# A change to a kernel

A Trainium2 kernel in Tile. Each change is traced through the code before it is run; then its result is given, and at the end why.

## The inputs

From the reference program:

~~~python
D_MODEL = 1024
BATCH = 1
SEQ = 1024
DEPTH = 1
DEC_BATCH = 8
DEC_SEQ = 4
PAST_LEN = 8192
PAGE_SIZE = 128
M_HEADS = 16
M_HEAD_DIM = 64
M_INNER = M_HEADS * M_HEAD_DIM
M_GROUPS = 4
M_STATE = 128
M_CONV = 4
M_CONV_DIM = M_INNER + 2 * M_GROUPS * M_STATE
M_CHUNK = 64
M_DT_MIN = 0.001
M_DT_MAX = 0.1
H_HEADS = 8
H_KEY = 128
H_VAL = 128
H_QK = H_HEADS * H_KEY
H_INNER = H_HEADS * H_VAL
H_CHUNK = 32
D_FF = 2816
ALPHA = (2.0 * DEPTH) ** 0.25
BETA = (8.0 * DEPTH) ** -0.25
EPS = 1e-5
F32 = jnp.float32
_IN_SIZES = (M_INNER, M_CONV_DIM, M_HEADS, H_QK, H_QK, H_INNER, H_INNER, D_MODEL, D_MODEL)
IN_COLS = sum(_IN_SIZES)
kernel_name = 'hybrid_ssd_hgrn2_macaron_deepnorm_step'
_first_inputs = setup_inputs
_narrow_inputs = setup_inputs
~~~

The reference program's inputs, by name, type and shape:

~~~text
x_prompt: float32 [1, 1024, 1024]
x_sample: float32 [8, 4, 1024]
state_conv: float32 [1, 8, 3, 2048]
state_ssm: float32 [1, 8, 16, 64, 128]
state_hgrn: float32 [1, 8, 8, 128, 128]
ffn1_w_gate: float32 [1, 1024, 2816]
ffn1_w_up: float32 [1, 1024, 2816]
ffn1_w_down: float32 [1, 2816, 1024]
ln1_g: float32 [1, 1024]
ln1_b: float32 [1, 1024]
w_in: float32 [1, 1024, 9232]
conv_w: float32 [1, 4, 2048]
conv_b: float32 [1, 2048]
dt_bias: float32 [1, 16]
a_log: float32 [1, 16]
d_skip: float32 [1, 16]
m_norm_w: float32 [1, 1024]
w_m_out: float32 [1, 1024, 1024]
hgrn_lb_param: float32 [2, 1024]
h_norm_w: float32 [1, 1024]
w_h_out: float32 [1, 1024, 1024]
w_o: float32 [1, 1024, 1024]
ln2_g: float32 [1, 1024]
ln2_b: float32 [1, 1024]
ffn2_w_gate: float32 [1, 1024, 2816]
ffn2_w_up: float32 [1, 1024, 2816]
ffn2_w_down: float32 [1, 2816, 1024]
ln3_g: float32 [1, 1024]
ln3_b: float32 [1, 1024]
~~~

## The kernel

This version passes the check below. Parts that the changes do not touch are left out, as marked.

~~~python
from collections import deque
from contextlib import ExitStack
import numpy as np
import concourse.bacc as bacc
import concourse.bass as bass
import concourse.tile as tile
from concourse import mybir
from concourse.bass_utils import run_bass_kernel_spmd
F32 = mybir.dt.float32
F32R = mybir.dt.float32r
U32 = mybir.dt.uint32
I32 = mybir.dt.int32
AF = mybir.ActivationFunctionType
ALU = mybir.AluOpType
P = 128
T = 1056
NT = 1024
CH = [(0, 384), (384, 384), (768, 288)]
# ... lines 19 to 24 stand in the diff
C_ID, C_TRI, C_ONE, C_MEAN, C_BD, C_SM, C_SB, C_SEL, C_SC, C_MK, C_END = 0, 128, 256, 384, 512, 640, 768, 896, 904, 1576, 1832
N_GATE_H, N_GATE_S = 4, 1
B_HGRN, B_SSD = 6.0, 7.7
def block_offset(b):
    c = 2 if b == 8 else b // 3
    return c, b * 128 - CH[c][0]
def shape_constants():
# ... lines 32 to 46 left out
    c[:, C_SC:C_SC + 672] = r
    m = np.arange(256)
    c[:, C_MK:C_END] = m % 32 // 4 == m // 32
    return c
def body(tc, I, O):
    nc = tc.nc
    V, A, G, PE = nc.vector, nc.scalar, nc.gpsimd, nc.tensor
# ... lines 54 to 68 stand in the diff
        ident = cst[:, C_ID:C_ID + P]
        tri = cst[:, C_TRI:C_TRI + P]
        ones = cst[:, C_ONE:C_ONE + P]
        omean = cst[:, C_MEAN:C_MEAN + P]
        one_col = cst[:, C_ONE:C_ONE + 1]
        mean_col = cst[:, C_MEAN:C_MEAN + 1]
        bd64 = cst[:, C_BD:C_BD + P]
        sm = cst[:, C_SM:C_SM + P]
        sb = cst[:, C_SB:C_SB + P]
        sel = cst[:, C_SEL:C_SEL + 8]
        identr = const.tile([P, P], F32R, name="identr")
        A.copy(identr, ident)
        vt = const.tile([P, 144], F32, name="vt")
        vh = const.tile([P, 144], F32, name="vh")
# ... lines 83 to 98 stand in the diff
            A.copy(dst_h, src)
            V.tensor_tensor(dst_l, src, dst_h.bitcast(F32), op=ALU.subtract)
        def load_half(srcs):
            w = raw_pool.tile([P, 544], F32, name="wraw", tag="wraw")
            n = 0
            for s, off, tot in srcs:
                if len(s.shape) == 2:
                    dma(w[:, 0:s.shape[1]], s)
                    n = s.shape[1]
                else:
                    k, f = s.shape[1], s.shape[2]
                    dma(w[:, 0:k * tot].rearrange("p (k f) -> p k f", f=tot)[:, :, off:off + f], s)
                    n = k * tot
            return w[:, 0:n]
        def split_half(w):
            n = w.shape[1]
            h = wgt_pool.tile([P, 544], F32R, name="wh", tag="wh")
            l = wgt_pool.tile([P, 544], F32R, name="wl", tag="wl")
            split(h[:, 0:n], l[:, 0:n], w)
            return h, l
        def load_cols(w, col):
            wr = w.rearrange("(k p) f -> p k f", p=P)
            return [load_half([(wr[:, 4 * i:4 * i + 4, col:col + P], 0, P)]) for i in range(2)]
        def split_cols(raws):
            hs = [split_half(r) for r in raws]
            return lambda k: tuple(t[:, (k % 4) * P:(k % 4 + 1) * P] for t in hs[k // 4])
        def col_unit(w, col):
            return split_cols(load_cols(w, col))
        def row_halves(w, t):
            return [split_half(load_half([(w[t * P:(t + 1) * P, 512 * i:512 * i + 512], 0, 512)])) for i in range(2)]
        def row_unit(w, t):
            hs = row_halves(w, t)
            return lambda m: tuple(x[:, (m % 4) * P:(m % 4 + 1) * P] for x in hs[m // 4])
        def acc3(ps, wgt, mov, first, last):
            PE.matmul(ps, lhsT=wgt[0], rhs=mov[0], start=first, stop=False)
            PE.matmul(ps, lhsT=wgt[0], rhs=mov[1], start=False, stop=False)
            PE.matmul(ps, lhsT=wgt[1], rhs=mov[0], start=False, stop=last)
# ... lines 136 to 142 stand in the diff
            for i, (off, n) in enumerate(spans(c)):
                for k, src in enumerate(srcs):
                    PE.matmul(ps[:n, i:i + 1], lhsT=src[:, off:off + n], rhs=col, start=k == 0, stop=k == len(srcs) - 1)
        def small(n):
            return tiny.tile([P, 4], F32, name=n, tag="tiny")
        def affine_sums(ps, c, a, b):
            v = small("v")
            if c == 2:
                G.memset(v, 1.0)
# ... lines 152 to 156 left out
        def rsqrt(v):
# ... lines 158 to 160 left out
            for _ in range(3):
                V.tensor_tensor(t, y, y, op=ALU.mult)
                V.scalar_tensor_tensor(t, t, -0.5, v, op0=ALU.mult, op1=ALU.mult)
                V.scalar_tensor_tensor(y, t, 1.5, y, op0=ALU.add, op1=ALU.mult)
            return y
        def spread(ps, y, c):
# ... lines 167 to 172 stand in the diff
            while queue and queue[0][0] <= 0:
                queue.popleft()[1]()
        def flush():
            while queue:
                queue.popleft()[1]()
        def add_feature(lp, sums, c, m):
            w = CH[c][1]
            if m == 0:
                sums[c] = lp.tile([P, 384], F32, name="tot", tag="tot", bufs=3)[:, 0:w]
            elif m == 1:
                G.tensor_tensor(sums[c], RES[c][:, 0, :], RES[c][:, 1, :], op=ALU.add)
            else:
                G.tensor_tensor(sums[c], sums[c], RES[c][:, m, :], op=ALU.add)
        def layer_norm(c, lp, tot, g, b, eps, residual, costs):
            w = CH[c][1]
            r = RES[c]
            st = {}
            def center():
                ps = bank(both=True)
                PE.matmul(ps[:, 0:w], lhsT=omean, rhs=tot, start=True, stop=True)
                odd = lp.tile([P, 384], F32, name="odd", tag="tot", bufs=3)[:, 0:w]
                for k in range(8):
                    V.tensor_tensor(r[:, k, :], r[:, k, :], ps[:, 0:w], op=ALU.subtract)
                    d = (tot, odd)[k % 2]
                    q = d if k < 2 else lp.tile([P, 384], F32, name="sq", tag="sq", bufs=3)[:, 0:w]
                    A.activation(q, r[:, k, :], AF.Square)
                    if k >= 2:
                        (V, G)[k % 2].tensor_tensor(d, d, q, op=ALU.add)
                st["sq"] = [tot, odd]
            def stats():
                ps = bank(both=True)
                token_sums(ps, st["sq"], mean_col, c)
                st["r"] = rsqrt(affine_sums(ps, c, 1.0, eps))
            def output():
                ps = bank(both=True)
                spread(ps, st["r"], c)
# ... lines 209 to 304 stand in the diff
            place[key + (c,)] = n_long[0] % 22
            t = pre[key + (c,)] = dst()
            if key[0] == "q":
                A.copy(t[:, 0:w], ps)
            elif key[0] == "f":
                A.activation(t[:, 0:w], ps, AF.Tanh, scale=-0.5)
            else:
                a = scratch()[:, 0:w]
                A.activation(a, ps, AF.Tanh, scale=0.5)
                V.scalar_tensor_tensor(t[:, 0:w], a, 1.0, ps, op0=ALU.add, op1=ALU.mult)
        n_long = [0]
# ... lines 316 to 341 stand in the diff
                    dma(rows[o:o + nr, 0:P], I[nm])
                dma(rows[0:64, P:2 * P], I["conv_w"])
                ps = bank(both=True)
                transpose(ps[:, 0:80], rows[0:80, 0:P], ident[:80, :80])
# ... lines 346 to 363 stand in the diff
        ymd = dram.tile([P, 8, T], F32, name="ymd")
        gates = [dram.tile([P, 8, T], F32, name=f"gate{i}") for i in range(2)]
        win = I["w_in"].rearrange("(k p) f -> p k f", p=P)
        long_pool = pool("long", 1, stack=early)
        with ExitStack() as st:
            wp = pool("mixw", 1, side="right", stack=st)
            cp = pool("mixc", 1, side="right", stack=st)
            def slot(n):
                return wp.tile([P, 384], F32, name=n, tag="w", bufs=16)
# ... lines 373 to 377 left out
            jobs, done, later = deque(), set(), []
# ... lines 379 to 388 left out
            def run_part():
                prepare(0)
                load(1)
                tag, _, _, parts, _, unit = jobs[0]
                cost, fn = parts.popleft()
# ... lines 394 to 403 left out
            def after(n, fn):
                later.append((state["tick"] + n, fn))
# ... lines 406 to 420 left out
            def proj_part(c, fn):
                def part(unit):
                    ps = bank()[:, 0:CH[c][1]]
                    project(ps, unit, c)
                    fn(c, ps)
# ... lines 426 to 428 left out
            def add_gate(i, m):
                def fn(c, ps):
                    o, w = CH[c]
                    s = slot("gate")[:, 0:w]
                    A.activation(s, ps, AF.Tanh, scale=0.5)
                    dma(gates[i][:, m, o:o + w], s)
# ... lines 435 to 456 left out
            def conv_part(ft):
                def fn(c, ps):
                    U = cp.tile([P, 388], F32, name="U", tag="U", bufs=2)
# ... lines 460 to 466 left out
                    else:
                        A.copy(U[:, 3:259], ps[:, 0:256])
                        us = U[:, 259:315].rearrange("p (b t) -> p b t", t=7)
# ... lines 470 to 475 left out
                    acc = slot("cacc")
# ... lines 477 to 484 left out
                    th = slot("th")
# ... lines 486 to 497 left out
            with ExitStack() as st2:
# ... lines 499 to 524 left out
                def add_v(j):
                    n = 272 if j == 0 else 256
                    def load_v():
                        hs = []
                        for i in range(4):
                            ks = slice(2 * i, 2 * i + 2)
                            s = [(win[:, ks, V0 + 256 * j:V0 + 256 * j + 256], 0, n)]
                            if j == 0:
                                s.append((win[:, ks, DT0:DT0 + 16], 256, n))
                            hs.append(load_half(s))
                        return hs
                    def part(b):
                        def fn(hs):
                            c, off = block_offset(b)
                            m = 32 if b == 8 else P
                            if b % 3 == 0:
                                vtile[j, c] = hp.tile([P, 3, 256], F32, name="v", tag="v", bufs=5)
# ... lines 542 to 548 stand in the diff
                                A.copy(v3[0:32], ps[0:32, 0:256])
                                A.copy(v3[64:96], ps[0:32, 0:256])
                                V.tensor_tensor(v3[32:64], ps[0:32, 0:256], v3[0:32].bitcast(F32), op=ALU.subtract)
                            if j == 0:
                                V.tensor_copy(dtr[:m, b, :], ps[:m, 256:272])
                        return 2.6, fn
                    add_job(("v", j), load_v, lambda rs: [split_half(r) for r in rs], [part(b) for b in range(9)])
                def add_head(h):
                    for key, base in (("f", F0), ("q", Q0), ("og", OG0)):
# ... lines 558 to 560 left out
                lft, hst, S = {}, {}, {}
# ... lines 562 to 571 left out
                def chunk_start(h, c):
# ... lines 573 to 585 left out
                    d3 = ex[:, 18:18 + nb]
# ... lines 587 to 613 left out
                def chunk_operands(h, c, m6, d6, cc):
# ... lines 615 to 617 left out
                    kd, qd, qe, ke, kq, d3, dsm = hst[h, c]
# ... lines 619 to 633 left out
                def head_block(h, b):
                    c, off = block_offset(b)
# ... lines 636 to 641 left out
                    kd, qd, qe, ke, kq, d3, dsm = hst[h, c]
                    o, ss = hst[h, c, "o"], hst[h, c, "ss"]
                    hs = slice((h % 2) * P, (h % 2 + 1) * P)
                    n = 32 if b == 8 else P
                    bs = slice(off, off + n)
# ... lines 647 to 651 left out
                    def prompt_block():
                        p1 = bank(True)
# ... lines 654 to 704 left out
                        def update(kt, b0, m, s0):
                            vx = wp.tile([P, 384], F32R, name="vx", tag="w", bufs=16)[0:96, 0:m * P].rearrange("p (b v) -> p b v", v=P)
                            G.tensor_tensor(vx, vstack[h // 2][:, hs].bitcast(F32).unsqueeze(1).to_broadcast([96, m, P]),
                                            sel[0:96, b0:b0 + m].unsqueeze(2).to_broadcast([96, m, P]), op=ALU.mult)
                            def third():
                                p5 = bank(True)
                                PE.matmul(p5[:, 0:m * P], lhsT=kt, rhs=vx.rearrange("p b v -> p (b v)"), start=True, stop=True)
                                for i in range(m):
                                    V.scalar_tensor_tensor(s0[:, i, :], s0[:, i, :], dsm[:, b0 + i:b0 + i + 1],
                                                           p5[:, i * P:(i + 1) * P], op0=ALU.mult, op1=ALU.add)
                                dma(O["new_hgrn_sample"][b0:b0 + m, h].rearrange("b k v -> k b v"), s0)
                            after(1, third)
# ... lines 717 to 731 left out
                            V.scalar_tensor_tensor(y, ps[:, 0:w], vh[:, HNW + h:HNW + h + 1], pre["og", h, c][:, 0:w],
                                                   op0=ALU.mult, op1=ALU.mult)
# ... lines 734 to 828 left out
            with ExitStack() as st2:
# ... lines 830 to 849 left out
                def group_block(g, b):
# ... lines 851 to 887 left out
                    def second():
# ... lines 889 to 896 left out
                        for j in range(2):
                            for s in range(2):
                                hh = 2 * j + s
# ... lines 900 to 933 left out
                    def sample(b0, n, j, shared):
# ... lines 935 to 943 left out
                        def first():
# ... lines 945 to 950 left out
                        def second():
# ... lines 952 to 957 left out
                            tmp = block([3, 4], "ytmp")[:, 0:n, :]
# ... lines 959 to 972 left out
                    def norm():
                        sq = slot("sq")[:, 0:w]
                        s2 = slot("s2")[:, 0:w]
# ... lines 976 to 1003 left out
                def conv_out(q):
# ... lines 1005 to 1007 left out
                    for i in range(2):
                        nv = slot("nv")
                        A.copy(nv[0:27, 0:256], ps[0:27, 256 * i:256 * i + 256])
                        cs = slice(512 * q + 256 * i, 512 * q + 256 * i + 256)
# ... lines 1012 to 1020 left out
                for g in range(4):
# ... lines 1022 to 1025 left out
                    for b in range(9):
# ... lines 1027 to 1030 left out
                        if b < 8:
                            extra.append(lambda: decay_start(g, b + 1))
                        elif g < 3:
                            extra.append(lambda: decay_start(g + 1, 0))
                        stage(B_SSD, extra)
                for _ in range(10):
                    stage(B_SSD)
                while jobs:
# ... lines 1039 to 1048 stand in the diff
                def op_slot():
                    while True:
                        t = op.tile([P, 384], F32R, name="op", tag="op")
                        n_op[0] += 1
                        if n_op[0] - 1 not in late:
                            return t
                def operand(src, w, half=False):
# ... lines 1056 to 1063 left out
                def branch(c, i, yd, wname):
# ... lines 1065 to 1067 left out
                        t = yin_pool.tile([P, 384], F32, name="yin", tag="yin")[:, 0:w]
                        dma(t, yd[:, k, o:o + w])
                        mov.append(operand(t, w))
                    for m in range(8):
# ... lines 1072 to 1074 left out
                        ps = bank(both=True)[:, 0:w]
                        for k in range(8):
                            acc3(ps, u(k), mov[k], k == 0, k == 7)
                        r = RES[c][:, m, :]
                        if i == 1:
                            V.scalar_tensor_tensor(r, g, 1.0, ps, op0=ALU.add, op1=ALU.mult)
                        else:
                            V.scalar_tensor_tensor(g, g, 1.0, ps, op0=ALU.add, op1=ALU.mult)
# ... lines 1083 to 1093 stand in the diff
                        for k in range(8):
                            acc3(ps, u(k), mov[k], k == 0, k == 7)
# ... lines 1096 to 1109 stand in the diff
            dma(gb[:, 1, :], I["ln3_b"].partition_broadcast(P))
            def finish(c, terms):
                for b in BLKS[c]:
                    n, off = 32 if b == 8 else 128, block_offset(b)[1]
                    cols = slice(CH[c][0] + off, CH[c][0] + off + n)
                    y = fp.tile([P, 1024], F32, name="yout", tag="yout", bufs=3)
                    stt = tiny.tile([P, 16], F32, name="stt", tag="stt", bufs=3)
# ... lines 1117 to 1133 left out
                    for q in range(2):
                        qs = slice(512 * q, 512 * q + 512)
                        if b == 8 and q == 0:
                            V.scalar_tensor_tensor(y[:n, qs], pss[q][:n, :], stt[:n, 12:13], gb[:n, 0, qs], op0=ALU.subtract, op1=ALU.mult)
                            V.scalar_tensor_tensor(y[:n, qs], y[:n, qs], rstd, gb[:n, 1, qs], op0=ALU.mult, op1=ALU.add)
                        else:
                            A.activation(y[:n, qs], pss[q][:n, :], AF.Identity, scale=rstd, bias=stt[:n, 14:15])
                            V.tensor_tensor(y[:n, qs], y[:n, qs], gb[:n, 0, qs], op=ALU.mult)
                            (V if b == 8 else G).tensor_tensor(y[:n, qs], y[:n, qs], gb[:n, 1, qs], op=ALU.add)
                        if b == 8:
# ... lines 1144 to 1150 stand in the diff
    "new_conv_prompt": ((3, 2048), (1, 1, 3, 2048)),
    "new_ssm_prompt": ((16, 64, 128), (1, 1, 16, 64, 128)),
    "new_hgrn_prompt": ((8, 128, 128), (1, 1, 8, 128, 128)),
    "new_conv_sample": ((24, 2048), (1, 8, 3, 2048)),
# ... lines 1155 to 1170 left out
def kernel(**inputs):
    nc = bacc.Bacc("TRN2", target_bir_lowering=False, num_devices=1)
    arrays = host_arrays(inputs)
    I = {k: nc.dram_tensor(f"in_{k}", v.shape, mybir.dt.from_np(v.dtype), kind="ExternalInput").ap()
# ... lines 1175 to 1180 left out
~~~

## The check

Each version is built for the chip and then run in the instruction-level simulator with its race detector on. The run must end, and the outputs must be finite and agree with the reference within bounds. A version can fail by a data race, a semaphore race, a deadlock, NaN or inf, wrong values, a read of memory that it has not written, or a refusal by the build. The simulator fills memory that was never written with NaN and refuses most reads of bytes that still belong to an earlier tile. Tile gives a tile its slot at its first write; tiles of one tag take their slots in the order in which the code first writes them, while other ready work may be reordered; a deadlock over slots is found when the kernel is built.

## Change 1, to the kernel above

~~~diff
--- before.py
+++ after.py
@@ -19,6 +19,11 @@
 BLKS = [[0, 1, 2], [3, 4, 5], [6, 7, 8]]
 SG = [(0, 3), (3, 3), (6, 2)]
 DFF_T = 22
+NI = 264
+FIRST = (1, 2, 6, 5, 7, 3, 4)
+STEADY = (1, 6, 2, 5, 7, 3, 4)
+COMBO = {1: "11", 2: "21", 3: "22", 4: "t4", 5: "t1", 6: "t2", 7: "t3"}
+AHEAD = 4
 ALPHA = 2.0 ** 0.25
 EPS = 1e-5
 Z0, X0, DT0, Q0, F0, V0, OG0, GM0, GH0 = 0, 1024, 3072, 3088, 4112, 5136, 6160, 7184, 8208
@@ -54,15 +59,20 @@
     dma = nc.sync.dma_start
     with ExitStack() as ctx:
         def pool(name, bufs=1, stack=ctx, **k):
-            return stack.enter_context(tc.tile_pool(name=name, bufs=bufs, **k))
+            return stack.enter_context(tc.tile_pool(name=name, bufs=bufs, reuse_waits="tile", **k))
         const = pool("const")
         tiny = pool("tiny", 12)
-        act_pool = pool("act")
+        act_pool = pool("act", 16)
         raw_pool = pool("raw", 6)
         wgt_pool = pool("wgt", 6)
-        yin_pool = pool("yin", 2)
-        dense = pool("dense", 3, space=bass.MemoryType.PSUM)
-        mixps = pool("mixps", 5, space=bass.MemoryType.PSUM)
+        banks = {}
+        bank_stack = [ExitStack()]
+        def open_banks(up):
+            bank_stack[0].close()
+            bank_stack[0] = ctx.enter_context(ExitStack())
+            banks.clear()
+            for n, bufs in (("su", 3), ("aux", 2)) if up else (("dense", 3), ("mixps", 5)):
+                banks[n] = pool(n, bufs, stack=bank_stack[0], space=bass.MemoryType.PSUM)
         dram = pool("dram", space=bass.MemoryType.DRAM)
         cst = const.tile([P, C_SC], F32, name="cst")
         dma(cst[:, 0:P], I["consts"][:, 0:P])
@@ -83,16 +93,22 @@
         RES = []
         def residual_tiles(rp):
             RES[:] = [rp.tile([P, 8, w], F32, name=f"res{c}") for c, (_, w) in enumerate(CH)]
-        XH = [act_pool.tile([P, 8, w], F32R, name=f"xh{c}") for c, (_, w) in enumerate(CH)]
-        XL = [act_pool.tile([P, 8, w], F32R, name=f"xl{c}") for c, (_, w) in enumerate(CH)]
+        def wide(name, dt=F32R):
+            return act_pool.tile([P, T], dt, name=name, tag="a")
+        XH, XL = [], []
+        def xcols(c, k):
+            o, w = CH[c]
+            return XH[k][:, o:o + w], XL[k][:, o:o + w]
         flip = [0]
         def bank(mixer=False, both=False):
+            if "aux" in banks:
+                return banks["aux"].tile([P, 512], F32, name="px", tag="px")
             if both:
                 flip[0] += 1
                 mixer = flip[0] % 8 > 2
             if mixer:
-                return mixps.tile([P, 512], F32, name="pm", tag="pm")
-            return dense.tile([P, 512], F32, name="pd", tag="pd")
+                return banks["mixps"].tile([P, 512], F32, name="pm", tag="pm")
+            return banks["dense"].tile([P, 512], F32, name="pd", tag="pd")
         def transpose(out, src, unit):
             PE.transpose(out, src, unit)
         def split(dst_h, dst_l, src):
@@ -136,7 +152,7 @@
         def project(ps, unit, c):
             w = CH[c][1]
             for k in range(8):
-                acc3(ps[:, 0:w], unit(k), (XH[c][:, k, :], XL[c][:, k, :]), k == 0, k == 7)
+                acc3(ps[:, 0:w], unit(k), xcols(c, k), k == 0, k == 7)
         def spans(c):
             return [(0, P), (P, P), (2 * P, CH[c][1] - 2 * P)]
         def token_sums(ps, srcs, col, c):
@@ -167,6 +183,7 @@
             for i, (off, n) in enumerate(spans(c)):
                 transpose(ps[:, off:off + n], y[:n, i:i + 1].to_broadcast([n, P]), ident[:n, :n])
         queue = deque()
+        normed = set()
         def tick(cost):
             if queue:
                 queue[0][0] -= cost
@@ -209,96 +226,210 @@
                 for k in range(8):
                     rk, gk, bk = r[:, k, :], vt[:, g + k:g + k + 1], vt[:, b + k:b + k + 1]
                     V.scalar_tensor_tensor(rk, rk, gk, ps[:, 0:w], op0=ALU.mult, op1=ALU.mult)
-                    hi, lo = XH[c][:, k, :], XL[c][:, k, :]
+                    if residual is not None:
+                        A.activation(rk, rk, AF.Identity, bias=bk)
+                        if k % 4 == 3:
+                            o = CH[c][0]
+                            dma(residual[:, k - 3:k + 1, o:o + w], r[:, k - 3:k + 1, :])
+                        continue
+                    hi, lo = xcols(c, k)
                     if k % 4 == 0:
                         A.activation(hi, rk, AF.Identity, bias=bk)
                         V.scalar_tensor_tensor(lo, rk, bk, hi.bitcast(F32), op0=ALU.add, op1=ALU.subtract)
-                        if residual:
-                            G.tensor_scalar(rk, rk, bk, None, op0=ALU.add)
                     else:
                         A.activation(rk, rk, AF.Identity, bias=bk)
                         A.copy(hi, rk)
                         G.tensor_tensor(lo, rk, hi.bitcast(F32), op=ALU.subtract)
-            for cost, fn in zip(costs, (center, stats, output)):
+            normed.discard(c)
+            def finished():
+                output()
+                normed.add(c)
+            for cost, fn in zip(costs, (center, stats, finished)):
                 queue.append([cost, fn])
-        N_LAST = 2
-        HEAD0 = [("f", 0), ("q", 0), ("f", 1), ("q", 1), ("og", 0), ("og", 1), ("f", 2), ("q", 2), ("og", 2)]
-        LN1_COST = [(3, 9, 6), (3, 9, 6), (3, 9, 6)]
+        TAIL = 4
+        HEAD0 = [(key, c) for c in range(3) for key in ("f", "q", "og")]
+        LN1_COST = [(2, 6, 4), (2, 6, 4), (2, 7, 5)]
         LN2_COST = [(3, 6, 6), (5, 10, 6), (1, 7, 3)]
-        def ffn(fp, wg, wu, wd, after, each=None, before=None, then=None, finish=None):
-            hid = {}
-            def up(t, cs=(0, 1, 2), before=None):
-                if before:
-                    wr = wg.rearrange("(k p) f -> p k f", p=P)
-                    hs = []
-                    for q in range(2):
-                        before(0, [q])
-                        hs.append(split_half(load_half([(wr[:, 4 * q:4 * q + 4, 0:P], 0, P)])))
-                    dma(cst[:, P:C_SC], I["consts"][:, P:C_SC])
-                    ug = lambda k: tuple(x[:, (k % 4) * P:(k % 4 + 1) * P] for x in hs[k // 4])
+        hidd = dram.tile([P, DFF_T, T], F32, name="hidd")
+        xd = [dram.tile([P, 8, T], F32, name=f"xd{i}") for i in range(2)]
+        def combo_tiles(alloc):
+            return {COMBO[m]: (alloc(f"ch{m}"), alloc(f"cl{m}")) for m in STEADY}
+        def act_combos():
+            x = combo_tiles(lambda n: act_pool.tile([P, 4, NI], F32R, name=n, tag="a"))
+            pair = [act_pool.tile([P, 2, 2, NI], F32, name=f"blk{i}", tag="a") for i in range(2)]
+            return x, pair
+        def build_combos(x, src, tmp, r):
+            ks = slice(2 * r, 2 * r + 2)
+            b11, b12, b21, b22 = src
+            d1, d3, d4, d2 = tmp
+            def half(n, v):
+                def go():
+                    hi, lo = x[n]
+                    split(hi[:, ks, :], lo[:, ks, :], v)
+                return go
+            def diff(eng, d, a, b):
+                return lambda: eng.tensor_tensor(d, a, b, op=ALU.subtract)
+            return [half("11", b11), half("21", b21), diff(V, d1, b12, b11), diff(G, d3, b22, b12), half("22", b22),
+                    diff(V, d2, b22, d1), half("t2", d2), half("t1", d1), half("t3", d3), diff(V, d4, b21, d2), half("t4", d4)]
+        def reload_combos(x, pair, store, i):
+            def loads(r):
+                def go():
+                    for kp in range(2):
+                        for s in range(2):
+                            o = (2 * i + s) * NI
+                            dma(pair[kp][:, s], store[:, 4 * kp + 2 * r:4 * kp + 2 * r + 2, o:o + NI])
+                return go
+            src = [pair[0][:, 0], pair[0][:, 1], pair[1][:, 0], pair[1][:, 1]]
+            out = []
+            for r in range(2):
+                out += [loads(r)] + build_combos(x, src, src, r)
+            return out
+        def up_phase(evp, wg, wu, XC, steps, between):
+            prods = [(s, m) for s, st in enumerate(steps) for m in (FIRST if s == 0 else STEADY)]
+            W = [dict() for _ in steps]
+            views = [w.rearrange("(k p) f -> p k f", p=P) for w in (wg, wu)]
+            sil, acc = {}, {}
+            def quarter(s, kp, ph):
+                if (kp, ph) not in W[s]:
+                    kind, t, _ = steps[s]
+                    col = (t + ph) * P
+                    W[s][kp, ph] = load_half([(views[kind][:, 4 * kp:4 * kp + 4, col:col + P], 0, P)])
+                return W[s][kp, ph]
+            def add(s, n, a, b, op):
+                t = W[s][n] = evp.tile([P, 512], F32, name="ws", tag="ws", bufs=4)
+                G.tensor_tensor(t, a, b, op=op)
+            def sums(s, m):
+                if m == 6:
+                    add(s, "s1", quarter(s, 0, 1), quarter(s, 1, 1), ALU.add)
+                    add(s, "s2", W[s]["s1"], quarter(s, 0, 0), ALU.subtract)
+                elif m == 7:
+                    add(s, "s3", quarter(s, 0, 0), quarter(s, 0, 1), ALU.subtract)
+                elif m == 3:
+                    add(s, "s4", quarter(s, 1, 0), W[s]["s2"], ALU.subtract)
+            def loads(s, m):
+                for q in {1: [(0, 0)], 6: [(0, 1), (1, 1)], 2: [(1, 0)]}.get(m, []):
+                    quarter(s, *q)
+            def halves(s, m):
+                src = {1: (0, 0), 2: (1, 0), 3: "s4", 4: (1, 1), 5: "s1", 6: "s2", 7: "s3"}[m]
+                W[s]["w", m] = split_half(W[s][src])
+            at = [0, 0, 0]
+            def advance(n):
+                for i, (fn, d) in enumerate(((loads, AHEAD + 6), (sums, AHEAD + 2), (halves, AHEAD))):
+                    while at[i] < min(n + d, len(prods)):
+                        fn(*prods[at[i]])
+                        at[i] += 1
+            def part(n):
+                return evp.tile([P, 2, NI], F32, name=n, tag="part", bufs=4)
+            def result(s, ph, tau, base, ps, ins):
+                kind, t, _ = steps[s]
+                ni = len(ins)
+                if kind == 0:
+                    g = sil[t, ph, tau, ins[0]] = evp.tile([P, 2, NI], F32, name="sil", tag="sil", bufs=5)
+                    g = g[:, 0:ni]
+                    if base is None:
+                        A.activation(g, ps, AF.Silu)
+                    else:
+                        V.tensor_tensor(g, base, ps, op=ALU.add)
+                        A.activation(g, g, AF.Silu)
                 else:
-                    ug = col_unit(wg, t * P)
-                uu = col_unit(wu, t * P)
-                if t not in hid:
-                    hid[t] = tuple(fp.tile([P, T], F32R, name=n, tag=n, bufs=3) for n in ("hh", "hl"))
-                hh, hl = hid[t]
+                    h = evp.tile([P, 2, NI], F32, name="hid", tag="hid", bufs=4)[:, 0:ni]
+                    g = sil.pop((t, ph, tau, ins[0]))[:, 0:ni]
+                    if base is None:
+                        V.tensor_tensor(h, ps, g, op=ALU.mult)
+                    else:
+                        V.tensor_tensor(h, base, ps, op=ALU.add)
+                        V.tensor_tensor(h, h, g, op=ALU.mult)
+                    o = hidd[:, t + ph, :].rearrange("p (i s c) -> p i s c", i=2, s=2)
+                    dma(o[:, ins[0]:ins[0] + ni, tau, :], h)
+            for n, (s, m) in enumerate(prods):
+                advance(n)
+                ins = steps[s][2]
+                ni = len(ins)
+                if m in (1, 6, 5, 7):
+                    acc[m] = banks["su"].tile([P, 2, 512], F32, name="ps", tag="ps")
+                ps = acc[{2: 1, 3: 5, 4: 7}.get(m, m)]
+                wh, wl = W[s].pop(("w", m))
+                for j, i in enumerate(ins):
+                    xh, xl = XC[i][COMBO[m]]
+                    o = ps[:, j, 0:NI]
+                    for k in range(4):
+                        f = m in (1, 6, 5, 7) and k == 0
+                        ws = slice(k * P, (k + 1) * P)
+                        more = m in (2, 3, 4)
+                        for q, (w, x) in enumerate(((wh, xh), (wh, xl), (wl, xh))):
+                            PE.matmul(o, lhsT=w[:, ws], rhs=x[:, k, :], start=f and q == 0, stop=k == 3 and q == 2,
+                                      skip_group_check=more)
+                v = ps[:, 0:ni, 0:NI]
+                if m == 1:
+                    acc["s1"] = part("s1")[:, 0:ni]
+                    A.copy(acc["s1"], v)
+                elif m == 6:
+                    acc["p"] = part("pp")[:, 0:ni]
+                    V.tensor_tensor(acc["p"], acc["s1"], v, op=ALU.add)
+                elif m == 2:
+                    result(s, 0, 0, None, v, ins)
+                elif m == 5:
+                    acc["q"] = part("qq")[:, 0:ni]
+                    V.tensor_tensor(acc["q"], acc["p"], v, op=ALU.add)
+                elif m == 7:
+                    result(s, 1, 1, acc["q"], v, ins)
+                elif m == 3:
+                    result(s, 0, 1, acc["p"], v, ins)
+                else:
+                    result(s, 1, 0, acc["p"], v, ins)
+                between(n, ni)
+        STEPS = [(k, t, (i,)) for i, ts in ((0, (0, 2)), (1, (0, 2))) for t in ts for k in range(2)]
+        STEPS += [(k, t, (0, 1)) for t in range(4, DFF_T, 2) for k in range(2)]
+        def run_jobs(jobs, n):
+            for _ in range(min(n, len(jobs))):
+                jobs.popleft()()
+        hid = {}
+        def load_hid(hst, f, alloc):
+            hh, hl = hid[f] = alloc("hh"), alloc("hl")
+            for i in range(2):
+                h = slice(528 * i, 528 * i + 528)
+                t = hst.tile([P, 528], F32, name="hst", tag="hst", bufs=3)
+                dma(t, hidd[:, f, h])
+                split(hh[:, h], hl[:, h], t)
+        def load_res(store):
+            for k in range(8):
+                for c, (o, w) in enumerate(CH):
+                    dma(RES[c][:, k, :], store[:, k, o:o + w])
+        def down_half(ts, us, half, cs, each=None):
+            for m in range(4 * half, 4 * half + 4):
                 for c in cs:
-                    if before and c:
-                        before(c)
-                    if c == 2 and t == 0:
-                        flush()
-                    o, w = CH[c]
-                    pg, pu = bank(both=True), bank(both=True)
-                    project(pg, ug, c)
-                    s = fp.tile([P, 384], F32, name="sil", tag="sil")[:, 0:w]
-                    A.activation(s, pg[:, 0:w], AF.Silu)
-                    tick(w * 0.0102)
-                    project(pu, uu, c)
-                    V.tensor_tensor(s, pu[:, 0:w], s, op=ALU.mult)
-                    split(hh[:, o:o + w], hl[:, o:o + w], s)
-                    tick(w * 0.0102)
-            def down(ts, cs=None):
-                us = [row_unit(wd, t) for t in ts]
-                def part(m, c):
                     o, w = CH[c]
                     ps = bank(both=True)[:, 0:w]
                     for i, t in enumerate(ts):
                         hh, hl = hid[t]
-                        acc3(ps, us[i](m), (hh[:, o:o + w], hl[:, o:o + w]), i == 0, i == len(ts) - 1)
+                        u = tuple(x[:, (m % 4) * P:(m % 4 + 1) * P] for x in us[i])
+                        acc3(ps, u, (hh[:, o:o + w], hl[:, o:o + w]), i == 0, i == len(ts) - 1)
                     r = RES[c][:, m, :]
                     if ts[0] == 0:
                         V.scalar_tensor_tensor(r, r, 2 * ALPHA, ps, op0=ALU.mult, op1=ALU.add)
                     else:
                         V.tensor_tensor(r, r, ps, op=ALU.add)
+                    if each:
+                        each(c, m)
                     tick(len(ts) * w * 0.00128)
-                for m in range(8):
-                    for c in cs or range(3):
-                        part(m, c)
-                        if cs and each:
-                            each(c, m)
-            n = DFF_T - N_LAST
-            up(0, before=before)
-            up(1)
-            if then:
-                then()
-            for t in range(0, n, 2):
-                if t + 2 < n:
-                    up(t + 2)
-                down((t, t + 1))
-                if t + 3 < n:
-                    up(t + 3)
-            for c in range(3):
-                for t in range(n, DFF_T):
-                    up(t, [c])
-                ts = tuple(range(n, DFF_T))
-                if finish:
-                    finish(c, [hid[t] + (row_halves(wd, t),) for t in ts])
-                else:
-                    down(ts, [c])
-                    after(c)
+        def row_half(w, t, i):
+            return split_half(load_half([(w[t * P:(t + 1) * P, 512 * i:512 * i + 512], 0, 512)]))
+        def down_start(hst, wd):
+            for f in range(3):
+                load_hid(hst, f, wide)
+            return [row_half(wd, f, 0) for f in range(3)]
+        def down_main(hst, wd, us):
+            for g in range(0, DFF_T - TAIL, 3):
+                ts = (g, g + 1, g + 2)
+                us2 = [row_half(wd, f, 1) for f in ts]
+                down_half(ts, us, 0, range(3))
+                if g + 3 < DFF_T - TAIL:
+                    for f in range(g + 3, g + 6):
+                        load_hid(hst, f, wide)
+                    us = [row_half(wd, f, 0) for f in range(g + 3, g + 6)]
+                down_half(ts, us2, 1, range(3))
         LN1G, LN1B, LN2G, LN2B, CB, MNW, HNW, LB, CW = 0, 8, 16, 24, 32, 48, 56, 64, 80
         early = ctx.enter_context(ExitStack())
-        early_pool = pool("early", 1, stack=early)
         pre, place = {}, {}
         def keep(key, c, ps, dst, scratch):
             w = CH[c][1]
@@ -316,26 +447,36 @@
         def early_slot():
             n_long[0] += 1
             return early_pool.tile([P, 384], F32, name="e", tag="e", bufs=9)
+        open_banks(True)
+        xc0, pair = act_combos()
         with ExitStack() as st:
-            residual_tiles(pool("res1", side="right", stack=st))
-            fp = pool("ffn1", 4, side="right", stack=st)
-            lp = pool("ln1", 2, side="right", stack=st)
-            def load_x(c, qs=(0, 1)):
-                for b, q in [(b, q) for q in qs for b in BLKS[c]]:
-                    n = 128 if b < 8 else 32
-                    off = block_offset(b)[1]
-                    src = I["x_prompt"][b * P:(b + 1) * P, :] if b < 8 else I["x_sample"]
-                    xt = raw_pool.tile([P, 544], F32, name="xt", tag="wraw")
-                    dma(xt[:n, 0:512], src[:, 512 * q:512 * q + 512])
-                    ps = bank(both=True)
-                    for f in range(4):
-                        transpose(ps[:, f * n:(f + 1) * n], xt[:n, f * P:(f + 1) * P], ident[:n, :n])
-                    ks, ts = slice(4 * q, 4 * q + 4), slice(off, off + n)
-                    hi, lo = XH[c][:, ks, ts], XL[c][:, ks, ts]
-                    split(hi, lo, ps[:, 0:4 * n].rearrange("p (f t) -> p f t", f=4))
-                    G.tensor_tensor(RES[c][:, ks, ts], hi.bitcast(F32), lo.bitcast(F32), op=ALU.add)
+            evp = pool("ev1", 1, stack=st)
+            x32_stack = st.enter_context(ExitStack())
+            x32_pool = pool("x32", side="right", stack=x32_stack)
+            X32 = [x32_pool.tile([P, 8, 2 * NI], F32, name=f"x32{i}") for i in range(2)]
+            turn = [0]
+            def load_block(b, q):
+                n = 128 if b < 8 else 32
+                src = I["x_prompt"][b * P:(b + 1) * P, :] if b < 8 else I["x_sample"]
+                xt = raw_pool.tile([P, 544], F32, name="xt", tag="wraw")
+                dma(xt[:n, 0:512], src[:, 512 * q:512 * q + 512])
+                ps = bank()
+                for f in range(4):
+                    transpose(ps[:, f * n:(f + 1) * n], xt[:n, f * P:(f + 1) * P], ident[:n, :n])
+                pv = ps[:, 0:4 * n].rearrange("p (f t) -> p f t", f=4)
+                for i in range(2):
+                    lo, hi = max(b * P, 528 * i), min(b * P + n, 528 * i + 528)
+                    if lo < hi:
+                        turn[0] += 1
+                        d, s = X32[i][:, 4 * q:4 * q + 4, lo - 528 * i:hi - 528 * i], pv[:, :, lo - b * P:hi - b * P]
+                        if turn[0] % 2:
+                            A.copy(d, s)
+                        else:
+                            V.tensor_copy(d, s)
+            def store_x(i, q):
+                dma(xd[0][:, 4 * q:4 * q + 4, 528 * i:528 * i + 528], X32[i][:, 4 * q:4 * q + 4, :])
             def load_rows():
-                rows = fp.tile([P, 256], F32, name="rows", tag="sil")
+                rows = evp.tile([P, 256], F32, name="rows", tag="part", bufs=4)
                 for i, (nm, nr) in enumerate([("ln1_g", 8), ("ln1_b", 8), ("ln2_g", 8), ("ln2_b", 8), ("conv_b", 16),
                                               ("m_norm_w", 8), ("h_norm_w", 8), ("hgrn_lb_param", 16)]):
                     o = [0, 8, 16, 24, 32, 48, 56, 64][i]
@@ -346,18 +487,62 @@
                 transpose(ps[:, 80:144], rows[0:64, P:2 * P], ident[:64, :64])
                 A.copy(vt, ps[:, 0:144])
                 V.tensor_scalar(vh, vt, 0.5, None, op0=ALU.mult)
+            for bs in ((0, 1, 2), (3, 4)):
+                for q in range(2):
+                    for b in bs:
+                        load_block(b, q)
+            def block_views(i, r):
+                return [X32[i][:, 4 * kp + 2 * r:4 * kp + 2 * r + 2, s * NI:(s + 1) * NI] for kp in range(2) for s in range(2)]
+            tmp = [pair[0][:, 0], pair[0][:, 1], pair[1][:, 0], pair[1][:, 1]]
+            first = [build_combos(xc0, block_views(0, r), tmp, r) for r in range(2)]
+            for fns in (first[0][0:2], first[1][0:2], first[0][2:], first[1][2:]):
+                for fn in fns:
+                    fn()
+            jobs = deque()
+            jobs.extend([lambda q=q: store_x(0, q) for q in range(2)])
+            jobs.append(lambda: dma(cst[:, P:C_SC], I["consts"][:, P:C_SC]))
+            for b in range(5, 9):
+                jobs.extend([lambda b=b, q=q: load_block(b, q) for q in range(2)])
+            jobs.extend([lambda q=q: store_x(1, q) for q in range(2)])
+            jobs.append(load_rows)
+            xc1 = {}
+            def open_second():
+                x32_stack.close()
+                p1 = pool("c1a", 1, side="right", stack=st)
+                xc1.update(combo_tiles(lambda n: p1.tile([P, 4, NI], F32R, name=n)))
+                jobs.extend(reload_combos(xc1, pair, xd[0], 1))
+            jobs.append(open_second)
+            up_phase(evp, I["ffn1_w_gate"], I["ffn1_w_up"], [xc0, xc1], STEPS, lambda n, ni: run_jobs(jobs, 2))
+        early_pool = pool("early", 1, stack=early)
+        open_banks(False)
+        with ExitStack() as st:
+            residual_tiles(pool("res1", side="right", stack=st))
+            hst = pool("hst1", side="right", stack=st)
+            wd = I["ffn1_w_down"]
+            us = down_start(hst, wd)
+            load_res(xd[0])
+            lp = pool("ln1", 2, side="right", stack=st)
+            tp = pool("tail1", 1, side="right", stack=st)
+            down_main(hst, wd, us)
+            tail = tuple(range(DFF_T - TAIL, DFF_T))
+            for f in tail:
+                load_hid(hst, f, lambda n: tp.tile([P, T], F32R, name=n, tag="th", bufs=2 * TAIL))
+            XH[:] = [wide(f"xh{k}") for k in range(8)]
+            XL[:] = [wide(f"xl{k}") for k in range(8)]
             sums = {}
-            ffn(fp, I["ffn1_w_gate"], I["ffn1_w_up"], I["ffn1_w_down"],
-                lambda c: layer_norm(c, lp, sums[c], LN1G, LN1B, 4 * EPS, False, LN1_COST[c]), lambda c, m: add_feature(lp, sums, c, m), load_x, load_rows)
+            for c in range(3):
+                for half in range(2):
+                    down_half(tail, [row_half(wd, f, half) for f in tail], half, [c], lambda c, m: add_feature(lp, sums, c, m))
+                layer_norm(c, lp, sums[c], LN1G, LN1B, 4 * EPS, None, LN1_COST[c])
             units = {}
             for key, c in HEAD0:
-                if c == 2:
-                    flush()
+                while c not in normed:
+                    queue.popleft()[1]()
                 if key not in units:
                     units[key] = col_unit(I["w_in"], {"f": F0, "q": Q0, "og": OG0}[key])
                 ps = bank(both=True)[:, 0:CH[c][1]]
                 project(ps, units[key], c)
-                keep((key, 0), c, ps, early_slot, lambda: fp.tile([P, 384], F32, name="sil", tag="sil"))
+                keep((key, 0), c, ps, early_slot, lambda: lp.tile([P, 384], F32, name="sq", tag="sq", bufs=3))
                 tick(CH[c][1] * 0.0102)
         acumd = dram.tile([144, P], F32, name="acumd")
         yhd = dram.tile([P, 8, T], F32, name="yhd")
@@ -542,7 +727,7 @@
                             ps = bank()
                             for k in range(8):
                                 w = tuple(t[:, (k % 2) * n:(k % 2 + 1) * n] for t in hs[k // 2])
-                                acc3(ps[:m, 0:n], (XH[c][:, k, off:off + m], XL[c][:, k, off:off + m]), w, k == 0, k == 7)
+                                acc3(ps[:m, 0:n], (XH[k][:, b * P:b * P + m], XL[k][:, b * P:b * P + m]), w, k == 0, k == 7)
                             A.copy(vtile[j, c][:m, b % 3, :], ps[:m, 0:256])
                             if b == 8:
                                 v3 = vstack[j] = hp.tile([96, 256], F32R, name="v3", tag="v3", bufs=2)
@@ -1039,10 +1224,12 @@
                     run_part()
         early.close()
         with ExitStack() as st:
-            residual_tiles(pool("res2", side="right", stack=st))
-            lp = pool("ln2", 2, side="right", stack=st)
+            res2_stack = st.enter_context(ExitStack())
+            residual_tiles(pool("res2", side="right", stack=res2_stack))
+            lp = pool("ln2", 2, side="right", stack=res2_stack)
             with ExitStack() as st2:
                 op = pool("outp", 32, stack=st2)
+                yin_pool = pool("yin", 2, side="right", stack=st2)
                 gp = pool("gatep", 2, stack=st2)
                 late = {place["x", ft, 2] for ft in (6, 7, 11, 15)} | {place["z", ft, 2] for ft in (6, 7)}
                 n_op = [0]
@@ -1083,11 +1270,17 @@
                             G.tensor_tensor(r, r, g, op=ALU.add)
                         tick(w * 0.0102)
                 sums = {}
+                combos, jobs = [], deque()
                 def mix_out(c):
                     w = CH[c][1]
                     mov = [operand(RES[c][:, k, :], w, True) for k in range(8)]
                     for k in range(8):
-                        G.tensor_tensor(RES[c][:, k, :], XH[c][:, k, :].bitcast(F32), XL[c][:, k, :].bitcast(F32), op=ALU.add)
+                        xh, xl = xcols(c, k)
+                        G.tensor_tensor(RES[c][:, k, :], xh.bitcast(F32), xl.bitcast(F32), op=ALU.add)
+                    if c == 2:
+                        flush()
+                        combos.extend(act_combos())
+                        jobs.extend(reload_combos(combos[0], combos[1], xd[1], 0))
                     for m in range(8):
                         u = col_unit(I["w_o"], m * P)
                         ps = bank(both=True)[:, 0:w]
@@ -1096,14 +1289,39 @@
                         r = RES[c][:, m, :]
                         V.scalar_tensor_tensor(r, r, ALPHA, ps, op0=ALU.mult, op1=ALU.add)
                         add_feature(lp, sums, c, m)
+                        run_jobs(jobs, 3)
                         tick(w * 0.0102)
-                    layer_norm(c, lp, sums[c], LN2G, LN2B, EPS, True, LN2_COST[c])
+                    layer_norm(c, lp, sums[c], LN2G, LN2B, EPS, xd[1], LN2_COST[c])
                 for c in range(3):
                     branch(c, 1, yhd, "w_h_out")
                     if c:
                         mix_out(c - 1)
                     branch(c, 0, ymd, "w_m_out")
                 mix_out(2)
+                run_jobs(jobs, len(jobs))
+            xc0, pair = combos
+            open_banks(True)
+            ev_stack = st.enter_context(ExitStack())
+            evp = pool("ev2", 1, stack=ev_stack)
+            xc1, jobs, opened = {}, deque(), []
+            def between(n, ni):
+                tick(ni * 1.43)
+                if n == 13:
+                    flush()
+                    res2_stack.close()
+                    p1 = pool("c1b", 1, side="right", stack=ev_stack)
+                    xc1.update(combo_tiles(lambda n: p1.tile([P, 4, NI], F32R, name=n)))
+                    jobs.extend(reload_combos(xc1, pair, xd[1], 1))
+                run_jobs(jobs, 2)
+            up_phase(evp, I["ffn2_w_gate"], I["ffn2_w_up"], [xc0, xc1], STEPS, between)
+            ev_stack.close()
+            open_banks(False)
+            residual_tiles(pool("res3", side="right", stack=st))
+            hst = pool("hst2", side="right", stack=st)
+            wd = I["ffn2_w_down"]
+            us = down_start(hst, wd)
+            load_res(xd[1])
+            wt = pool("wt", 1, side="right", stack=st)
             fp = pool("ffn2", 4, stack=st)
             gb = fp.tile([P, 2, 1024], F32, name="gb", tag="gb", bufs=1)
             dma(gb[:, 0, :], I["ln3_g"].partition_broadcast(P))
@@ -1144,7 +1362,21 @@
                             dma(dst[:, qs], y[:n, qs])
                     if b != 8:
                         dma(dst, y[:n, :])
-            ffn(fp, I["ffn2_w_gate"], I["ffn2_w_up"], I["ffn2_w_down"], None, finish=finish)
+            down_main(hst, wd, us)
+            tail = range(DFF_T - TAIL, DFF_T)
+            for f in tail:
+                load_hid(hst, f, wide)
+            terms = []
+            for f in tail:
+                us = []
+                for q in range(2):
+                    h = wt.tile([P, 512], F32R, name="th", tag="th", bufs=2 * TAIL)
+                    l = wt.tile([P, 512], F32R, name="tl", tag="tl", bufs=2 * TAIL)
+                    split(h, l, load_half([(wd[f * P:(f + 1) * P, 512 * q:512 * q + 512], 0, 512)]))
+                    us.append((h, l))
+                terms.append(hid[f] + (us,))
+            for c in range(3):
+                finish(c, terms)
 _OUT = {
     "y_prompt": ((1024, 1024), (1, 1024, 1024)),
     "y_sample": ((32, 1024), (8, 4, 1024)),
~~~

### Trace

1. Hunks in order.
- Constants: `NI = 264`, product orders `FIRST`/`STEADY`, `COMBO`, `AHEAD = 4`.
- `pool`: every pool gets `reuse_waits="tile"`; `act` becomes 16 slots; PSUM pools are opened per phase (`su` 3, `aux` 2, or `dense` 3, `mixps` 5).
- `XH`/`XL` become `[P, T]` tiles of tag `a`; `bank` routes to `aux` in up phases.
- `project` reads `xcols`; `normed` is new.
- `layer_norm`: `residual` is a DRAM tile `xd[1]`, written by DMA.
- `ffn` is replaced by `up_phase` (seven products, DRAM `hidd`) and the down functions.
- First FFN: `X32`, `xd[0]`, `xc0`, `xc1`, pools `ev1`, `c1a`, `hst1`, `tail1`.
- `add_v` indexes `XH[k][:, b*P:...]`.
- `res2_stack`, `yin` moved, `mix_out(2)` builds combos from `xd[1]`.
- Second FFN: `ev2`, `c1b`, `res3`, `hst2`, `wt`; `finish` called per chunk.

2. Algebra. With x blocks b11 (kp0, s0), b12 (kp0, s1), b21 (kp1, s0), b22 (kp1, s1): t1 = b12−b11, t2 = b22−t1, t3 = b22−b12, t4 = b21−t2. Weights Wkp,ph: s1 = W01+W11, s2 = s1−W00, s3 = W00−W01, s4 = W10−s2.
- (0,0) = P1+P2 = W00·b11 + W10·b21.
- p = P1+P6 = 2W00b11 − W00b22 + W00b12 + s1·t2.
- (0,1) = p+P5+P3: s1(t2+t1) = s1·b22, and s4·b22 = W10b22 − s1b22 + W00b22, leaving 2W00b11 + W00b12 + W10b22. That carries a surplus, so P6 is redone in step 3.

3. Correction: s2·t2 = s1·t2 − W00(b22 − b12 + b11), so p = s1·t2 − W00b22 + W00b12; P1 cancels. Then (0,1) = W00b12 + W10b22, as wanted. (1,1) = p+P5+P7 = s1b22 − W00b22 + W00b12 + (W00−W01)(b22−b12) = W11b22 + W01b12. (1,0) = p+P7+P4 = s1t2 − W01(b22−b12) + W11(b21−t2) = W01b11 + W11b21. All four match. In `reload_combos` tmp aliases src: d1→b11, d3→b12, d4→b21, d2→b22. `half("11")` and `half("21")` come first, d1 reads b12 before d3 overwrites it, `half("22")` and d3 read b22 before d2 overwrites it. The in-place order is sound.

4. PSUM. `su` tile `[P, 2, 512]` fp32 is two banks: 3×2 + 2 = 8. Each j owns a bank; N = 264 ≤ 512. Products 2, 3, 4 accumulate with `start` false onto 1, 5, 7 after a read of the partial sum. The Trainium skill, "PSUM — Partial Sum Buffer", states that `last_mm` leaves the written bits set and that a synchronised mid-group read is allowed; no other `start` hits those banks. Slots: four allocations per step on three slots. In `FIRST`, tile 7 needs tile 1's slot, freed by product 2, already issued; next step's tile 1 takes tile 6's. In `STEADY` likewise product 2 precedes 7. No cycle.

5. Weight lookahead at `advance(0)`: loads for 10 products give 4 quarters of step 0 and 4 of step 1, eight `wraw` tiles on six slots. Do loads 7 and 8 wait on something behind them? `sums` over products 0–5 (1,2,6,5,7,3) and `halves` over 0–3 read W00, W10, W01 last, and these depend only on earlier loads; `ws` holds s1–s4 in four slots and four `wh` of six suffice. Three slots free. Later, `load_block`'s `xt` in the same tag is released by transposes needing `aux` banks drained by copies only. Next-step s1 takes a `ws` slot freed by an earlier sum, split four products ahead. The chain resolves.

6. `sil`: gate step writes four tiles, five slots. The next gate's first result uses the fifth; all four are popped by the up step in between. `part` holds s1, pp, qq plus `rows`; s1 dies at product 6. Keys `(t, ph, tau, ins[0])` match between kinds.

7. First-FFN jobs: 2+1+8+2+1 = 14 jobs finish at n=6; `open_second` runs at n=7 and queues 24 jobs, finishing by n=19. `xc1` is first read at step 4, n=28. `X32[0]` columns 0–527 come from blocks 0–4 (block 4: 512–527 to tile 0, 528–639 to tile 1); blocks 5–8 fill tile 1 to 1055. `store_x(1, q)` precedes the reload, so `xd[0]` is written first.

8. `hidd` coverage: STEPS gives t = 0, 2 for each i separately and t = 4..20 for both; t+ph reaches 21. The view (i s c) = 2·2·264 = 1056 agrees with `o = (2*i+s)*NI`. Every byte is written before `load_hid`.

9. Tag `a`, 16 slots of 4224 B: 14 combos + 2 `pair` = 16. `down_main`: groups g = 0..15, six tiles live plus six prefetched. `XH`/`XL` take 16 after the last main group is released; the first tail lives in `tp`. In `mix_out(2)` the `G.tensor_tensor` over `xcols(2, k)` is the last read of XH/XL before `act_combos`; `mov` comes from `op`. `down_half` for g=0 needs us (3) and us2 (3) = six `wh` slots; tail halves need four, then four more waiting on PE progress in order. No mutual wait.

10. `xd[1]` reads in `mix_out(2)`: i=0 covers tokens 0–527, in chunks 0 and 1; `flush()` leaves neither `output` queued. i=1 covers 528–1055, queued after the `flush()` at n=13; 24 jobs at two per trip from n=13 end at n=24, before 28. `output` with `residual` writes no XH, and DMAs k 0–3 and 4–7. DRAM tiles are pool tiles, tracked like `yhd`.

11. Constants and `vt`. `cst[:, P:C_SC]` is DMAed at job 2; `omean` is first read in layer norm 1. `load_rows` precedes it too.

12. HEAD0: `while c not in normed` pops until `finished(c)`, so `project` reads written columns. Three `col_unit`s stay live over three chunks: 6 `wh`, 6 `wl`, exactly the pool; earlier `row_half` tiles have no later readers. After c=2 the queue is empty. Nine keeps fill nine `e` slots.

13. Pool order. PSUM reopen inside the `st` scope while layer norm 2 of chunk 2 is queued: its closures call `bank` at run time and get `aux`. Right side: `res2`, `ln2` close at n=13 before `c1b` opens; `ev2` sits left. `x32` closes before `c1a`. Stack order holds.

14. SBUF, KiB per partition. Common: act 66, raw 12.75, wgt 25.5, const about 5.2, tiny under 1: about 110.3. First down phase: early 13.5, res 33, hst 6.2, ln 9, tail 33 → 205.0. The Trainium skill, "SBUF — State Buffer", gives about 208 KiB usable. Bytes: 67584+13056+26112+3616+512+1152+13824+33792+6336+9216+33792 = 208992, plus tiny 384+192, 209568, under about 212,800. Further const or `ln1` tiles may stand in omitted lines. Up phases: ev 8+4×... ws 8, part 8.25, sil 10.3, hid 8.25 = 34.8; plus c1 57.75 → 202.9, about 207.8 kB, under. With res2+ln2 (42) instead: lower. Last phase: 110.3+33+6.2+32 (wt)+8+12 (gb, yout) = 201.5; the rest of `finish` is left out. The mixer gains `yin`'s 3 KiB back.

15. Operands. GpSimd touches only SBUF; each VectorE op has one PSUM input; float32r matmul inputs come from `split`. What `reuse_waits="tile"` does is left open here.

16. No printed line yields a fault. The riskiest access is the `start`-less accumulation of products 3 and 4, closed by `if m in (1, 6, 5, 7)` giving each its own banks; next come the tight SBUF totals and slot rings. The forecast is a pass.

Verdict before the run: it passes the check (chance of passing: 66 in 100).

### Result

The version passed the check. It also gave the right result on a Trainium2 chip.

## Why change 1 passed

A near version read memory that it had not written, or went out of bounds:

~~~text
RuntimeError: Attempt to read data for sbuf tensor xh0_7885 (id: 1014) accessed memory that's potentially conflicting with
  - hl_6734 (line 97, 
~~~

From that version to this one:

~~~diff
--- before.py
+++ after.py
@@ -184,4 +184,5 @@
                 transpose(ps[:, off:off + n], y[:n, i:i + 1].to_broadcast([n, P]), ident[:n, :n])
         queue = deque()
+        normed = set()
         def tick(cost):
             if queue:
@@ -240,9 +241,13 @@
                         A.copy(hi, rk)
                         G.tensor_tensor(lo, rk, hi.bitcast(F32), op=ALU.subtract)
-            for cost, fn in zip(costs, (center, stats, output)):
+            normed.discard(c)
+            def finished():
+                output()
+                normed.add(c)
+            for cost, fn in zip(costs, (center, stats, finished)):
                 queue.append([cost, fn])
         TAIL = 4
-        HEAD0 = [("f", 0), ("q", 0), ("f", 1), ("q", 1), ("og", 0), ("og", 1), ("f", 2), ("q", 2), ("og", 2)]
-        LN1_COST = [(3, 9, 6), (3, 9, 6), (3, 9, 6)]
+        HEAD0 = [(key, c) for c in range(3) for key in ("f", "q", "og")]
+        LN1_COST = [(2, 6, 4), (2, 6, 4), (2, 7, 5)]
         LN2_COST = [(3, 6, 6), (5, 10, 6), (1, 7, 3)]
         hidd = dram.tile([P, DFF_T, T], F32, name="hidd")
@@ -257,5 +262,5 @@
             ks = slice(2 * r, 2 * r + 2)
             b11, b12, b21, b22 = src
-            d1, d3, d2, d4 = tmp
+            d1, d3, d4, d2 = tmp
             def half(n, v):
                 def go():
@@ -490,6 +495,4 @@
                 return [X32[i][:, 4 * kp + 2 * r:4 * kp + 2 * r + 2, s * NI:(s + 1) * NI] for kp in range(2) for s in range(2)]
             tmp = [pair[0][:, 0], pair[0][:, 1], pair[1][:, 0], pair[1][:, 1]]
-            for a, b in zip(build_combos(xc0, block_views(0, 0), tmp, 0), build_combos(xc0, block_views(0, 1), tmp, 1)):
-                pass
             first = [build_combos(xc0, block_views(0, r), tmp, r) for r in range(2)]
             for fns in (first[0][0:2], first[1][0:2], first[0][2:], first[1][2:]):
@@ -534,6 +537,6 @@
             units = {}
             for key, c in HEAD0:
-                if c == 2:
-                    flush()
+                while c not in normed:
+                    queue.popleft()[1]()
                 if key not in units:
                     units[key] = col_unit(I["w_in"], {"f": F0, "q": Q0, "og": OG0}[key])
~~~

The weak place is the first read of the new `XH`/`XL` tiles. They take slots of tag `a` that held `hh`/`hl`, and `layer_norm` only queues the `output` that writes a chunk's columns. The rule comes from the code and the message: `output` for chunk c must be traced before `project(ps, units[key], c)`, or the read has no write to wait on and meets the earlier tile's bytes. `while c not in normed: queue.popleft()[1]()` enforces this for every chunk.

The near version flushed only `if c == 2` and left chunk 1 to `tick`. With costs (3, 9, 6), the eight ticks of 1.97 in chunk 1's tail and the eight of 1.47 in chunk 2's run `output` for chunk 0 and `center` for chunk 1, leaving its `stats` at 6.05. Two ticks of 3.92 after `("f", 0)` and `("q", 0)` run `stats`; `("f", 1)` then reads columns 384 to 767 of `xh0` with `output` still queued. The message names `xh0` against `hl`; the chunk comes from this count, likely, not from the message.

The kernel before the change had the same flush, order and costs. There the extra ticks in `up(t, [c])` left `output` for chunk 1 at 3.79, so the tick after `("f", 0)` ran it.

The trace in hindsight. Step 12 decided it, though step 16 ranked the `start`-less accumulation as riskiest, not the `normed` guard. Step 2 is false: "p = P1+P6 = 2W00b11 − W00b22 + W00b12 + s1·t2"; W00b11 cancels, p = s1·t2 − W00b22 + W00b12, as step 3 corrected. Step 15 is false in "float32r matmul inputs come from `split`": the `xcols` operands are written by `output` in `layer_norm`. Job counts (n=19, n=24, n=28) and the 208992 and 209568 byte totals recount correctly. Step 14 rested on left-out lines, step 10 on likeness to `yhd`, step 15 left `reuse_waits="tile"` open. The build and run settle SBUF fit, pool order and slot rings.

To carry over. When a change alters the work that drives a cost-ticked queue of deferred writers, run the ticks by hand up to the first reader of each chunk, or find the line that drains the queue until that chunk's writer has been traced.
